# A change to a kernel

A Trainium2 kernel in Tile. Each change is traced through the code before it is run; then its result is given, and at the end why.

## The inputs

From the reference program:

~~~python
D_MODEL = 2048
BATCH = 1
SEQ = 512
DEPTH = 2
MIX_WIDTH = D_MODEL
EPS = 1e-6
BLOCK = 128
NEG = -1e30
SWA_WIDTH = MIX_WIDTH // 2
SWA_HEAD_DIM = 64
SWA_Q_HEADS = SWA_WIDTH // SWA_HEAD_DIM
SWA_KV_HEADS = 2
SWA_GROUP = SWA_Q_HEADS // SWA_KV_HEADS
WINDOW = 128
MLA_WIDTH = MIX_WIDTH - SWA_WIDTH
MLA_V_DIM = 128
MLA_HEADS = MLA_WIDTH // MLA_V_DIM
MLA_NOPE_DIM = 128
MLA_ROPE_DIM = 64
MLA_QK_DIM = MLA_NOPE_DIM + MLA_ROPE_DIM
Q_LORA_RANK = 384
KV_LORA_RANK = 256
ROPE_THETA = 10000.0
A_Q = SWA_Q_HEADS * SWA_HEAD_DIM
A_KV = SWA_KV_HEADS * SWA_HEAD_DIM
A_GATE = SWA_WIDTH
B_GATE = MLA_WIDTH
IN_WIDTH = A_Q + 2 * A_KV + A_GATE + Q_LORA_RANK + KV_LORA_RANK + MLA_ROPE_DIM + B_GATE
DEPTH_2 = 1
N_META = 16
SB_HEADS = 8
SB_HEAD_DIM = D_MODEL // 16
SB_WIDTH = SB_HEADS * SB_HEAD_DIM
POOL_WINDOWS = (2, 4, 8, 16)
POOL_GROUPS = len(POOL_WINDOWS)
POOL_WIDTH = D_MODEL // 2
POOL_GROUP_DIM = POOL_WIDTH // POOL_GROUPS
Q_BLOCK = 128
RMS_EPS = 1e-6
def setup_inputs(seed=0):
    out = dict(first_inputs(seed))
    for name, value in second_inputs(seed + 1).items():
        if name != "x":
            out[name + "_2"] = value
    return out
def setup_inputs(seed=0):
    import zlib
    import numpy as np
    out = dict(_drawn_inputs(seed))
    spreads = {}
    factors = {'attn_norm_g': 6.916,
     'swa_sinks': 3.745,
     'q_a_norm_g': 8.0,
     'kv_a_norm_g': 8.0,
     'meta_tokens_2': 4.388,
     'norm_gain_2': 5.622,
     'final_gain_2': 2.845}
    for name, (base, spread) in spreads.items():
        noise = np.random.default_rng([zlib.crc32(name.encode()), seed]).standard_normal(out[name].shape)
        drawn = base * np.exp(spread * noise) if base else spread * noise
        out[name] = __import__('jax').numpy.asarray(drawn.astype(out[name].dtype))
    for name, factor in factors.items():
        out[name] = (out[name] * factor).astype(out[name].dtype)
    return out
~~~

## The kernel

This version passes the check below. Parts that the changes do not touch are left out, as marked.

~~~python
import math
from collections import deque
from contextlib import ExitStack
import numpy as np
import concourse.bass as bass
import concourse.tile as tile
from concourse import mybir
from concourse.masks import make_identity
from concourse._compat import with_exitstack
F32 = mybir.dt.float32
F32R = mybir.dt.float32r
AF = mybir.ActivationFunctionType
ALU = mybir.AluOpType
AX = mybir.AxisListType
P = 128
S = 512
NB = S // P
DM = 2048
NC = DM // P
DEPTH = 2
EPS = 1e-6
NEG = -1e30
NM = 16
W = S + NM
HW_ = W // 2
NPAIR = 8
NHEAD = 8
SB = 8
MLA_SCALE = 192.0 ** -0.5
SB_SCALE = 128.0 ** -0.5
SLOPES = [2.0 ** (-8.0 * (h + 1) / 16.0) for h in range(16)]
POOL_W = (2, 4, 8, 16)
NSLOT = 77
WCOLS = 1024
V_ATTN_G = 0
V_QA_G = V_ATTN_G + DEPTH * NC
V_KV_G = V_QA_G + DEPTH * 3
V_FIN1 = V_KV_G + DEPTH * 2
V_NORM2 = V_FIN1 + NC
V_PSC = V_NORM2 + NC
V_FIN2 = V_PSC + 8
V_SINK = V_FIN2 + NC
V_N = V_SINK + DEPTH * 16
C_COS = 0
C_SIN = C_COS + S
C_DELTA = C_SIN + S
C_DIAG = C_DELTA + 256
C_MASKB = C_DIAG + P
C_NTRI = C_MASKB + S
C_NTRIM = C_NTRI + P
C_NONE = C_NTRIM + P
C_WIN = C_NONE + P
C_ROWM = C_WIN + 240
C_N = C_ROWM + 8
@with_exitstack
def trunk_kernel(ctx, tc, xT, w_in, w_qkv, w_out, w_in2, w_pool, w_aup, w_pup, w_out2, metaT, vec, cst, outT):
    nc = tc.nc
    const = ctx.enter_context(tc.tile_pool(name="const", bufs=1))
    slots = ctx.enter_context(tc.tile_pool(name="slots", bufs=NSLOT))
    wp = ctx.enter_context(tc.tile_pool(name="wp", bufs=2))
    small = ctx.enter_context(tc.tile_pool(name="small", bufs=4))
    psum = ctx.enter_context(tc.tile_pool(name="psum", bufs=1, space=bass.MemoryType.PSUM))
    nc.scalar.preload_act_table_set("natural_log_exp_and_others")
    def slot(name, dt=F32, cols=S):
        t = slots.tile([P, W], dt, tag="s", name=name)
        return t[:, :cols]
    def ps_mm(name, cols=S):
        return psum.tile([P, S], F32, tag="mm", name=name, bufs=3)[:, :cols]
    def ps_at(name, cols=S):
        return psum.tile([P, S], F32, tag="at", name=name, bufs=5)[:, :cols]
    def f32(t):
        return t.bitcast(F32)
    def tt(out, a, b, op):
        nc.vector.tensor_tensor(out, a, b, op)
    def stt(out, a, s, b, op0, op1):
        nc.vector.scalar_tensor_tensor(out, a, s, b, op0, op1)
    def act(out, x, func, bias=0.0, scale=1.0, accum_out=None):
        if accum_out is None:
            nc.scalar.activation(out, x, func, bias=bias, scale=scale)
        else:
            nc.scalar.activation(out, x, func, bias=bias, scale=scale, accum_out=accum_out)
    def split(src, name, cols=S, hi=None, lo=None):
        if hi is None:
            hi = slot(name + "h", F32R, cols)
            lo = slot(name + "l", F32R, cols)
        nc.scalar.copy(hi, src)
        tt(lo, src, f32(hi), ALU.subtract)
        return hi, lo
    def mm3(out, ah, al, bh, bl, start, stop):
        nc.tensor.matmul(out, ah, bh, start=start, stop=False)
        nc.tensor.matmul(out, ah, bl, start=False, stop=False)
        nc.tensor.matmul(out, al, bh, start=False, stop=stop)
    vecs = const.tile([P, V_N], F32, name="vecs")
    nc.sync.dma_start(vecs, vec)
    ident = const.tile([P, P], F32, name="ident")
    make_identity(nc, ident)
    ones = const.tile([P, P], F32, name="ones")
    nc.vector.memset(ones, 1.0)
    def vcol(i):
        return vecs[:, i:i + 1]
    wq = deque()
    wready = deque()
    def load_w():
        src, n = wq.popleft()
        raw = wp.tile([P, WCOLS], F32, tag="wr", name="wr", bufs=3)[:, :n]
        hi = wp.tile([P, WCOLS], F32R, tag="wh", name="wh")[:, :n]
        lo = wp.tile([P, WCOLS], F32R, tag="wl", name="wl")[:, :n]
        nc.sync.dma_start(raw, src)
        nc.scalar.copy(hi, raw)
        tt(lo, raw, f32(hi), ALU.subtract)
        wready.append((hi, lo))
    def next_w():
        while len(wready) < 2 and wq:
            load_w()
        return wready.popleft()
    def gemm(nu, nk, rhs, wide=False):
        if wide:
            ps = [ps_mm("mmA", HW_), ps_mm("mmB", HW_)]
            cuts = [slice(0, HW_), slice(HW_, W)]
        else:
            ps = [ps_mm("mm")]
            cuts = None
        n = nu * nk
        for u in range(nu):
            wh, wl = next_w()
            for h in range(len(ps)):
                for k in range(nk):
                    c = u * nk + k
                    bh, bl = rhs(c)
                    if wide:
                        bh, bl = bh[:, cuts[h]], bl[:, cuts[h]]
                    elif bh.shape[1] == W:
                        bh, bl = bh[:, NM:W], bl[:, NM:W]
                    sl = slice(k * P, (k + 1) * P)
                    mm3(ps[h], wh[:, sl], wl[:, sl], bh, bl, c == 0, c == n - 1)
            yield None
        yield ps if wide else ps[0]
    side = deque()
    def step_side(n=1):
        for _ in range(n):
            for g in list(side)[:2]:
                try:
                    next(g)
                except StopIteration:
                    side.remove(g)
    def flush_side():
        while side:
            step_side()
    def run_gemm(nu, nk, rhs, wide=False, steps=1):
        res = None
        for r in gemm(nu, nk, rhs, wide):
            if r is None:
                step_side(steps)
            else:
                res = r
        return res
    def rsqrt_of(out, msum, inv_d, n):
        m = slot("rs_m", F32, n)
        t = slot("rs_t", F32, n)
        nc.vector.tensor_scalar(m, msum, inv_d, EPS, op0=ALU.mult, op1=ALU.add)
        act(t, m, AF.Ln)
        act(out, t, AF.Exp, scale=-0.5)
        stt(t, out, -0.5, out, ALU.mult, ALU.mult)
        tt(t, t, m, ALU.mult)
        stt(out, t, 1.5, out, ALU.add, ALU.mult)
    def colsum(acc, n=S):
        ps = ps_at("csum", n)
        nc.tensor.matmul(ps, ones, acc, start=True, stop=True)
        return ps
    class SumSq:
        def __init__(self, name, cols=S):
            self.acc = None
            self.name = name
            self.cols = cols
        def add(self, x, n=None):
            q = slot(self.name + "q", F32, self.cols)
            act(q, x, AF.Square)
            if self.acc is None:
                self.acc = q
            else:
                nc.gpsimd.tensor_tensor(self.acc, self.acc, q, ALU.add)
    def gate_sigmoid(g, name):
        a = slot(name + "a")
        act(a, g, AF.Abs)
        act(a, a, AF.Exp, scale=-1.0)
        act(a, a, AF.Ln, bias=1.0)
        stt(a, g, 0.0, a, ALU.min, ALU.subtract)
        act(a, a, AF.Exp)
        return a
    def gate_silu(ps, r, name):
        g = slot(name + "g")
        tt(g, ps, r, ALU.mult)
        a = gate_sigmoid(g, name)
        tt(g, g, a, ALU.mult)
        return g
    cos_t = slot("cos_t")
    sin_t = slot("sin_t")
    delta_t = slot("delta_t", F32, 256)
    diag_raw = slot("diag_raw", F32, P)
    diag_r = slot("diag_r", F32R, P)
    ident_r = const.tile([P, P], F32R, name="ident_r")
    nc.vector.tensor_copy(ident_r, ident)
    def load_consts1():
        nc.sync.dma_start(cos_t, cst[:, C_COS:C_COS + S])
        nc.sync.dma_start(sin_t, cst[:, C_SIN:C_SIN + S])
        nc.sync.dma_start(delta_t, cst[:, C_DELTA:C_DELTA + 256])
        nc.sync.dma_start(diag_raw, cst[:, C_DIAG:C_DIAG + P])
        nc.vector.tensor_copy(diag_r, diag_raw)
    xd = [tc.dram_tile([P, NC, S], F32, name=f"xd{i}") for i in range(2)]
    def split_g(x, g, name):
        hi = slot(name + "h", F32R)
        lo = slot(name + "l", F32R)
        nc.scalar.mul(hi, x, g)
        stt(lo, x, g, f32(hi), ALU.mult, ALU.subtract)
        return hi, lo
    def swa_prep(kf, vf):
        kz = []
        for kv in range(2):
            h = slot(f"kz{kv}h", F32R)
            l = slot(f"kz{kv}l", F32R)
            on = slice(kv * 64, kv * 64 + 64)
            off = slice(64 - kv * 64, 128 - kv * 64)
            nc.gpsimd.memset(f32(h[off]), 0.0)
            nc.gpsimd.memset(f32(l[off]), 0.0)
            split(kf[on], "", hi=h[on], lo=l[on])
# ... lines 226 to 243 left out
    def swa_pair(i, qps, r, kz, vz, nsink, gate, ydst):
# ... lines 245 to 248 left out
        nm = small.tile([P, 8], F32, tag="nm", name="nm")
        rs = small.tile([P, 8], F32, tag="rs", name="rs")
        es = small.tile([P, 8], F32, tag="es", name="es")
# ... lines 252 to 313 left out
    def lora_norm(pss, gcol, name):
        sq = SumSq(name + "s")
        for t in pss:
            sq.add(t)
        cs = colsum(sq.acc)
        rc = slot(name + "r")
        rsqrt_of(rc, cs, 1.0 / (len(pss) * P), S)
        out = []
        for k, t in enumerate(pss):
            tt(t, t, rc, ALU.mult)
            out.append(split_g(t, vcol(gcol + k), f"{name}{k}"))
        return out
    def rope_of(ps, name):
        a = slot(name + "a")
        b = slot(name + "b")
        tt(a, ps, cos_t, ALU.mult)
        for q in range(4):
            src = slice(32 * q, 32 * q + 32)
            d = 32 * (q ^ 1)
            tt(b[d:d + 32], ps[src], sin_t[src], ALU.mult)
        tt(a, a, b, ALU.add)
        return a
    def mla_proj(cqn, ckvn):
        res = {}
        wh, wl = next_w()
        for hh in range(2):
            ps = ps_mm("qn")
            for k in range(3):
                sl = slice(hh * 384 + k * P, hh * 384 + (k + 1) * P)
                mm3(ps, wh[:, sl], wl[:, sl], *cqn[k], k == 0, k == 2)
            res["qn", hh] = split(ps, f"qn{hh}")
        kn_w = [(wh[:, 768:1024], wl[:, 768:1024])]
        ps = ps_mm("kn")
        for k in range(2):
            sl = slice(k * P, (k + 1) * P)
            mm3(ps, kn_w[0][0][:, sl], kn_w[0][1][:, sl], *ckvn[k], k == 0, k == 1)
        res["kn", 0] = split(ps, "kn0")
        step_side()
        wh, wl = next_w()
        ps = ps_mm("qr")
        for k in range(3):
            sl = slice(k * P, (k + 1) * P)
            mm3(ps, wh[:, sl], wl[:, sl], *cqn[k], k == 0, k == 2)
        qr = rope_of(ps, "qr")
        for hh in range(2):
            t = slot(f"qrs{hh}", F32R)
            on = slice(64 * hh, 64 * hh + 64)
            off = slice(64 - 64 * hh, 128 - 64 * hh)
            split(qr[on], "", hi=t[on], lo=t[off])
            res["qr", hh] = t
        ps = ps_mm("kn")
        for k in range(2):
            sl = slice(384 + k * P, 384 + (k + 1) * P)
            mm3(ps, wh[:, sl], wl[:, sl], *ckvn[k], k == 0, k == 1)
        res["kn", 1] = split(ps, "kn1")
        wh, wl = next_w()
        for bb in range(2):
            ps = ps_mm("v")
            for b2 in range(2):
                b = bb * 2 + b2
                ts = slice(b * P, (b + 1) * P)
                for k in range(2):
                    ch, cl = ckvn[k]
                    sl = slice(k * 256, (k + 1) * 256)
                    dst = ps[:, b2 * 256:(b2 + 1) * 256]
                    mm3(dst, ch[:, ts], cl[:, ts], wh[:, sl], wl[:, sl], k == 0, k == 1)
            res["v", bb] = split(ps, f"v{bb}")
        step_side()
        return res
    def mla_head(h, pr, kr, gate, ydst):
        hh = h % 2
        qh, ql = pr["qn", hh]
        kh, kl = pr["kn", hh]
        qr = pr["qr", hh]
        krh, krl = kr
        yield
        nm = small.tile([P, 4], F32, tag="nm4", name="nm4")
        rs = small.tile([P, 4], F32, tag="rs4", name="rs4")
        pts = []
        for i in range(NB):
            n = (i + 1) * P
            sc = ps_at("msc")
            qs = slice(i * P, n)
            nc.tensor.matmul(sc[:, :n], qh[:, qs], kh[:, :n], start=True, stop=False)
            nc.tensor.matmul(sc[:, :n], qh[:, qs], kl[:, :n], start=False, stop=False)
            nc.tensor.matmul(sc[:, :n], ql[:, qs], kh[:, :n], start=False, stop=False)
            nc.tensor.matmul(sc[:, :n], qr[:, qs], krh[:, :n], start=False, stop=False)
            nc.tensor.matmul(sc[:, i * P:n], ident_r, diag_r, start=False, stop=False)
            nc.tensor.matmul(sc[:, :n], qr[:, qs], krl[:, :n], start=False, stop=True)
            p = slot("mp")
            nc.vector.tensor_reduce(nm[:, i:i + 1], sc[:, :n], AX.X, ALU.max, negate=True)
            nc.vector.tensor_scalar(nm[:, i:i + 1], nm[:, i:i + 1], MLA_SCALE, None, op0=ALU.mult)
            act(p[:, :n], sc[:, :n], AF.Exp, bias=nm[:, i:i + 1], scale=MLA_SCALE, accum_out=rs[:, i:i + 1])
            nc.vector.reciprocal(rs[:, i:i + 1], rs[:, i:i + 1])
            nc.vector.tensor_scalar(p[:, :n], p[:, :n], rs[:, i:i + 1], None, op0=ALU.mult)
            pts.append(p)
            yield
        o = ps_at("mo")
        for js in ((0,), (1, 3), (2,)):
            tp = ps_at("mtp")
            off = 0
            offs = {}
            for j in js:
                offs[j] = off
                for i in range(j, NB):
                    nc.tensor.transpose(tp[:, off:off + P], pts[i][:, j * P:(j + 1) * P], ident)
                    off += P
            th = slot("mTh", F32R)
            tl = slot("mTl", F32R)
            split(tp[:, :off], "", hi=th[:, :off], lo=tl[:, :off])
            for j in js:
                vh, vl = pr["v", j // 2]
                vs = slice((j % 2) * 256 + hh * P, (j % 2) * 256 + hh * P + P)
                cs = slice(offs[j], offs[j] + (NB - j) * P)
                mm3(o[:, j * P:], vh[:, vs], vl[:, vs], th[:, cs], tl[:, cs], j == 0, j == 2)
            yield
        y = slot("yb")
        tt(y, o, gate, ALU.mult)
        ydst[h] = y
    seq1 = [("cq", 0), ("cq", 1), ("cq", 2), ("ckv", 0), ("ckv", 1), ("kr", 0)]
    for p in range(4):
        seq1 += [("gb", 2 * p), ("gb", 2 * p + 1), ("p", p)]
    seq1 += [("ka", 0), ("va", 0), ("qa", 0)]
    for i in range(1, NPAIR):
        seq1 += [("qa", i), ("ga", i - 1)]
    seq1 += [("ga", NPAIR - 1)]
    seq2 = []
    for hd in range(SB):
        seq2 += [("k", hd), ("q", hd), ("v", hd), ("ga", hd)]
    for g in range(4):
        seq2 += [("u", 2 * g), ("u", 2 * g + 1), ("gp", 2 * g), ("gp", 2 * g + 1), ("pw", g)]
    for j in range(NC):
        seq2 += [("ma", j), ("mp", j), ("au", j), ("pu", j)]
    def plan():
        for lay in range(DEPTH):
            t = 0
            for kind, i in seq1:
                if kind == "p":
                    wq.append((w_qkv[lay, i, :, 0:1024], 1024))
                    wq.append((w_qkv[lay, i, :, 1024:1664], 640))
                    wq.append((w_qkv[lay, i, :, 1664:2176], 512))
                else:
                    for u in range(2):
                        wq.append((w_in[lay, t, u], WCOLS))
                    t += 1
            for j in range(NC):
                for u in range(2):
                    wq.append((w_out[lay, j, u], WCOLS))
        t = 0
        for kind, i in seq2:
            if kind == "pw":
                wq.append((w_pool[i], 512))
            elif kind == "au":
                wq.append((w_aup[i], WCOLS))
            elif kind == "pu":
                wq.append((w_pup[i], WCOLS))
            else:
                for u in range(2):
                    wq.append((w_in2[t, u], WCOLS))
                t += 1
        for j in range(NC):
            for u in range(2):
                wq.append((w_out2[j, u], WCOLS))
    plan()
    def layer(lay, h, r, x_src, x_dst):
        nsink = small.tile([P, 16], F32, tag="nsink", name="nsink", bufs=2)
        nc.vector.tensor_scalar(nsink, vecs[:, V_SINK + 16 * lay:V_SINK + 16 * lay + 16], -1.0, None, op0=ALU.mult)
        def scaled(name):
            ps = run_gemm(2, 8, hget)
            t = slot(name)
            tt(t, ps, r, ALU.mult)
            return t
        hget = lambda c: h[c]
        y = [None] * NC
        gate = {}
        cq, ckv = [], []
        cqn = ckvn = kr = kz = vz = ka = None
        for kind, i in seq1:
            if kind == "cq":
                cq.append(scaled("cq"))
                if i == 2:
                    cqn = lora_norm(cq, V_QA_G + 3 * lay, "cqn")
            elif kind == "ckv":
                ckv.append(scaled("ckv"))
                if i == 1:
                    ckvn = lora_norm(ckv, V_KV_G + 2 * lay, "ckvn")
            elif kind == "kr":
                krf = scaled("krf")
                kr = split(rope_of(krf, "kr"), "krs")
            elif kind == "gb":
                gate["b", i] = gate_silu(run_gemm(2, 8, hget, steps=2), r, "gb")
            elif kind == "p":
                pr = mla_proj(cqn, ckvn)
                for hh in range(2):
                    side.append(mla_head(2 * i + hh, pr, kr, gate["b", 2 * i + hh], y))
            elif kind == "ka":
                ka = scaled("kaf")
            elif kind == "va":
                kz, vz = swa_prep(ka, scaled("vaf"))
            elif kind == "qa":
                ps = run_gemm(2, 8, hget, steps=2)
                side.append(swa_pair(i, ps, r, kz, vz, nsink, gate, y))
                step_side()
            elif kind == "ga":
                gate["a", i] = gate_silu(run_gemm(2, 8, hget, steps=2), r, "ga")
        ys = [None] * NC
        def yget(c):
            if ys[c] is None:
                ys[c] = split(y[c], f"y{c}")
                y[c] = None
            return ys[c]
        sq = SumSq("x")
        if lay == 0:
            outs = []
        else:
            sq2 = SumSq("xg")
        res = []
        for j in range(NC):
            xo = slot("xo")
            nc.sync.dma_start(xo, x_src[:, j, :])
            ps = None
            for g in gemm(2, 8, yget):
                if g is None:
                    flush_side()
                else:
                    ps = g
            xn = slot("xn")
            tt(xn, ps, xo, ALU.add)
            nc.sync.dma_start(x_dst[:, j, :], xn)
            sq.add(xn)
            if lay == 0:
                res.append(split_g(xn, vcol(V_ATTN_G + NC * (lay + 1) + j), "h"))
            else:
                xg = slot("xg")
                nc.vector.tensor_scalar(xg, xn, vcol(V_FIN1 + j), None, op0=ALU.mult)
                sq2.add(xg)
                g2 = vcol(V_NORM2 + j)
                hi = slot("Xh", F32R, W)
                lo = slot("Xl", F32R, W)
                nc.scalar.mul(hi[:, NM:], xg, g2)
                stt(lo[:, NM:], xg, g2, f32(hi)[:, NM:], ALU.mult, ALU.subtract)
                mt = metas[:, j * NM:(j + 1) * NM]
                nc.scalar.mul(hi[:, :NM], mt, g2)
                stt(lo[:, :NM], mt, g2, f32(hi)[:, :NM], ALU.mult, ALU.subtract)
                res.append((hi, lo))
        r1 = slot("r", F32, S)
        rsqrt_of(r1, colsum(sq.acc), 1.0 / DM, S)
        if lay == 0:
            return res, r1
        cs2 = colsum(sq2.acc)
        s = slot("sc2", F32, W)
        m = slot("m2")
        tt(m, cs2, r1, ALU.mult)
        tt(m, m, r1, ALU.mult)
        rsqrt_of(s[:, NM:], m, 1.0 / DM, S)
        tt(s[:, NM:], s[:, NM:], r1, ALU.mult)
        rsqrt_of(s[:, :NM], colsum(metasq, NM), 1.0 / DM, NM)
        return res, r1, s
    sq0 = SumSq("x0")
    h = []
    for c in range(NC):
        xs = slot("xs")
        nc.sync.dma_start(xs, xT[:, c, :])
        h.append(split_g(xs, vcol(V_ATTN_G + c), "h"))
        sq0.add(xs)
        if c == 1:
            load_w()
            load_w()
    load_consts1()
    r0 = slot("r")
    rsqrt_of(r0, colsum(sq0.acc), 1.0 / DM, S)
    h, r = layer(0, h, r0, xT, xd[0])
    metas = slot("metas", F32, NM * NC)
    nc.sync.dma_start(metas, metaT)
    mq = slot("mq", F32, NM * NC)
    act(mq, metas, AF.Square)
    metasq = slot("metasq", F32, NM)
    nc.vector.tensor_reduce(metasq, mq.rearrange("p (c t) -> p t c", t=NM), AX.X, ALU.add)
    X2, r1, sc2 = layer(1, h, r, xd[0], xd[1])
    h = r = r0 = None
    maskB = slot("maskB", F32R)
# ... lines 595 to 599 left out
    VM = slot("VM", F32, P)
    rowm = small.tile([P, 8], F32, tag="rowm", name="rowm", bufs=1)
# ... lines 602 to 609 left out
    RM = slot("RM")
    def mms(out, ah, al, bh, bl, start, stop):
        nc.tensor.matmul(out, ah, bh, start=start, stop=False, skip_group_check=True)
        nc.tensor.matmul(out, ah, bl, start=False, stop=False, skip_group_check=True)
        nc.tensor.matmul(out, al, bh, start=False, stop=stop, skip_group_check=True)
    def mm2(out, a, bh, bl, start, stop):
        nc.tensor.matmul(out, a, bh, start=start, stop=False, skip_group_check=True)
        nc.tensor.matmul(out, a, bl, start=False, stop=stop, skip_group_check=True)
    def softplus(z, name):
        t = slot(name, F32, z.shape[1])
        act(t, z, AF.Abs)
        act(t, t, AF.Exp, scale=-1.0)
        act(t, t, AF.Ln, bias=1.0)
        stt(t, z, 0.0, t, ALU.max, ALU.add)
        return t
    WHERE = {0: (0, 0), 1: (1, 0), 3: (1, 384), 2: (2, 0)}
    def sb_head(hd, q, k, v, o_raw):
        qh, ql = q
        kh, kl = k
        vh, vl = v
        zb = [ps_at("zA"), ps_at("zB"), ps_at("zC", 256)]
        def region(j, frm=None):
            frm = j if frm is None else frm
            bk, c0 = WHERE[j]
            return bk, slice(c0 + (frm - j) * P, c0 + (NB - j) * P)
        def ks(j):
            return slice(NM + j * P, NM + (j + 1) * P)
# ... lines 637 to 646 left out
        def sp(j, frm=None):
            bk, sl = region(j, frm)
            return spt[bk][0][:, sl], spt[bk][1][:, sl]
# ... lines 650 to 687 left out
        o_raw[hd] = orw
    def wide(ps, name):
        t = slot(name, F32, W)
        tt(t[:, :HW_], ps[0], sc2[:, :HW_], ALU.mult)
        tt(t[:, HW_:], ps[1], sc2[:, HW_:], ALU.mult)
        return t
    sr = sc2[:, NM:]
    def v_prep(hd, vf):
        nc.gpsimd.tensor_copy(VM[:, hd * NM:(hd + 1) * NM], vf[:, :NM])
        tp = ps_at("vt")
        for j in range(NB):
            nc.tensor.transpose(tp[:, j * P:(j + 1) * P], vf[:, NM + j * P:NM + (j + 1) * P], ident)
        return split(tp, "v")
# ... lines 701 to 704 left out
    def meta_final():
# ... lines 706 to 710 left out
        L = slot("Lm")
# ... lines 712 to 721 left out
        for hd in range(SB):
# ... lines 723 to 732 left out
    def pool_sums(uf, w):
        cur = uf
        n = 1
        lo_c = 0
        while n < w:
            lo_c += n
            t = slot("pl", F32, W)
            nc.gpsimd.tensor_tensor(t[:, lo_c:], cur[:, lo_c:], cur[:, lo_c - n:W - n], ALU.add)
            cur = t
            n *= 2
        d = slot("pd")
        stt(d, cur[:, NM:], 1.0 / w, uf[:, NM:], ALU.mult, ALU.subtract)
        return split(d, "pd")
    x2 = lambda c: X2[c]
    merged = tc.dram_tile([P, NC, S], F32, name="merged")
    qkv = {}
    pooled = {}
    sa = sp_ = ya = None
    for kind, i in seq2:
        if kind == "k":
            qkv["k"] = split(wide(run_gemm(2, 8, x2, True), "kf"), "k", W)
        elif kind == "q":
            t = slot("qf")
            stt(t, run_gemm(2, 8, x2), SB_SCALE, sr, ALU.mult, ALU.mult)
            qkv["q"] = split(t, "q")
        elif kind == "v":
            qkv["v"] = v_prep(i, wide(run_gemm(2, 8, x2, True), "vf"))
            side.append(sb_head(i, qkv["q"], qkv["k"], qkv["v"], o_raw))
            if i == SB - 1:
                side.append(meta_final())
        elif kind == "ga":
            gates["a", i] = gate_silu(run_gemm(2, 8, x2), sr, "ga")
        elif kind == "u":
            pooled[i] = pool_sums(wide(run_gemm(2, 8, x2, True), "uf"), POOL_W[i // 2])
        elif kind == "gp":
            gates["p", i] = gate_silu(run_gemm(2, 8, x2), sr, "gp")
# ... lines 769 to 781 left out
        elif kind in ("ma", "mp"):
            ps = run_gemm(2, 8, x2)
            t = slot("sg")
            tt(t, ps, sr, ALU.mult)
            t = gate_sigmoid(t, "sg")
            if kind == "ma":
                sa = t
            else:
                sp_ = t
        elif kind == "au":
            ya = slot("ym")
            tt(ya, run_gemm(1, 8, lambda c: oa[c]), sa, ALU.mult)
        elif kind == "pu":
            yp = slot("yp")
            tt(yp, run_gemm(1, 8, lambda c: op[c]), sp_, ALU.mult)
            nc.gpsimd.tensor_tensor(ya, ya, yp, ALU.add)
            nc.sync.dma_start(merged[:, i, :], ya)
    X2 = oa = op = None
    mg = []
    for c in range(NC):
        t = slot("mgr")
        nc.sync.dma_start(t, merged[:, c, :])
        mg.append(split(t, f"mg{c}"))
    sq3 = SumSq("o")
    outs = []
    for j in range(NC):
        hs = slot("hs")
        nc.sync.dma_start(hs, xd[1][:, j, :])
        stt(hs, hs, vcol(V_FIN1 + j), r1, ALU.mult, ALU.mult)
        ps = run_gemm(2, 8, lambda c: mg[c])
        tt(hs, ps, hs, ALU.add)
        sq3.add(hs)
        outs.append(hs)
    r3 = slot("r3")
    rsqrt_of(r3, colsum(sq3.acc), 1.0 / DM, S)
    for j in range(NC):
        stt(outs[j], outs[j], vcol(V_FIN2 + j), r3, ALU.mult, ALU.mult)
        nc.sync.dma_start(outT[:, j, :], outs[j])
def _consts():
    c = np.zeros((P, C_N), np.float32)
    pos = np.arange(S, dtype=np.float32)
    inv = (np.float32(10000.0) ** (-np.arange(0, 64, 2, dtype=np.float32) / np.float32(64))).astype(np.float32)
    ang = (inv[:, None] * pos[None, :]).astype(np.float32)
    cos, sin = np.cos(ang), np.sin(ang)
    c[:, C_COS:C_COS + S] = np.tile(cos, (4, 1))
    c[:, C_SIN:C_SIN + S] = np.concatenate([sin, -sin, sin, -sin], 0)
    q = np.arange(P)[:, None]
    k = np.arange(256)[None, :]
    d = P + q - k
    c[:, C_DELTA:C_DELTA + 256] = np.where((d >= 0) & (d < P), d, 1e30)
    k = np.arange(P)[None, :]
    c[:, C_DIAG:C_DIAG + P] = np.where(k > q, NEG, 0.0)
    strict = np.where(q >= k, NEG, 0.0)
    c[:, C_MASKB:C_MASKB + P] = strict
    c[:, C_MASKB + 384:C_MASKB + 512] = strict
    c[:, C_NTRI:C_NTRI + P] = np.where(q >= k, -1.0, 0.0)
    c[:, C_NTRIM:C_NTRIM + P] = np.where((q >= k) & (q // NM == k // NM), -1.0, 0.0)
    c[:, C_NONE:C_NONE + P] = -1.0
    c[:, C_WIN + 112:C_WIN + 128] = -1.0
    c[:, C_ROWM:C_ROWM + 8] = q // NM == np.arange(8)[None, :]
    return c
def _tiles(w, rows=None):
    K, M = w.shape
    nk = min(K // P, 8)
    a = w.reshape(K // (nk * P), nk, P, M // P, P).transpose(3, 0, 2, 1, 4)
    return a.reshape(M // P, K // (nk * P), P, nk * P)
def _cols(v):
    return np.asarray(v).reshape(-1, P).T
_PAIR = np.concatenate([np.r_[i * 64:(i + 1) * 64, (i + 8) * 64:(i + 9) * 64] for i in range(NPAIR)])
def _in_cols():
    qa, ka, va, ga, cq, ckv, kr, gb = np.cumsum([0, 1024, 128, 128, 1024, 384, 256, 64])
    r = np.arange
    cols = [cq + r(384), ckv + r(256), kr + r(64), kr + r(64), gb + r(1024), ka + r(128), va + r(128)]
    cols.append(qa + _PAIR[:P])
    for i in range(1, NPAIR):
        cols += [qa + _PAIR[i * P:(i + 1) * P], ga + _PAIR[(i - 1) * P:i * P]]
    cols.append(ga + _PAIR[7 * P:])
    return np.concatenate(cols)
def _in2_cols():
    q, k, v, ga, u, gp, ma, mp = np.cumsum([0, 1024, 1024, 1024, 1024, 1024, 1024, 2048])
    cols = []
    for h in range(SB):
        cols += [k + h * P, q + h * P, v + h * P, ga + h * P]
    for g in range(4):
        cols += [u + 2 * g * P, u + (2 * g + 1) * P, gp + 2 * g * P, gp + (2 * g + 1) * P]
    for j in range(NC):
        cols += [ma + j * P, mp + j * P]
    return np.concatenate([c + np.arange(P) for c in cols])
def _qkv_pack(wq, wkv):
    def kc(w):
        return w.reshape(-1, P, w.shape[1]).transpose(1, 0, 2).reshape(P, -1)
    out = []
    for p in range(4):
        h0, h1 = 2 * p, 2 * p + 1
        qn = [kc(wq[:, h * 192:h * 192 + 128]) for h in (h0, h1)]
        kn = [kc(wkv[:, h * 256:h * 256 + 128]) for h in (h0, h1)]
        qr = kc(np.concatenate([wq[:, h * 192 + 128:(h + 1) * 192] for h in (h0, h1)], 1))
        v = kc(np.concatenate([wkv[:, h * 256 + 128:(h + 1) * 256] for h in (h0, h1)], 1))
        out.append(np.concatenate([qn[0], qn[1], kn[0], qr, kn[1], v], 1))
    return np.stack(out)
def kernel(**inputs):
    import concourse.bacc as bacc
    from concourse.bass_utils import run_bass_kernel_spmd
    a = {k: np.asarray(v) for k, v in inputs.items()}
    in_cols = _in_cols()
# ... lines 887 to 890 left out
        "w_in": np.stack([_tiles(a["w_in"][l][:, in_cols]) for l in range(DEPTH)]),
        "w_qkv": np.stack([_qkv_pack(a["w_q_b"][l], a["w_kv_b"][l]) for l in range(DEPTH)]),
        "w_out": np.stack([_tiles(a["w_out"][l][out_rows]) for l in range(DEPTH)]),
# ... lines 894 to 897 left out
        "w_out2": _tiles(a["w_out_2"][0]),
# ... lines 899 to 906 left out
    for name, v in host.items():
        v = np.ascontiguousarray(v)
        arrays[f"in_{name}"] = v
        args.append(nc.dram_tensor(f"in_{name}", v.shape, F32, kind="ExternalInput").ap())
    out = nc.dram_tensor("out_0", (P, NC, S), F32, kind="ExternalOutput").ap()
# ... lines 912 to 917 left out
~~~

## The check

Each version is built for the chip and then run in the instruction-level simulator with its race detector on. The run must end, and the outputs must be finite and agree with the reference within bounds. A version can fail by a data race, a semaphore race, a deadlock, NaN or inf, wrong values, a read of memory that it has not written, or a refusal by the build. The simulator fills memory that was never written with NaN and refuses most reads of bytes that still belong to an earlier tile. Tile gives a tile its slot at its first write; tiles of one tag take their slots in the order in which the code first writes them, while other ready work may be reordered; a deadlock over slots is found when the kernel is built.

## Change 1, to the kernel above

~~~diff
--- before.py
+++ after.py
@@ -30,7 +30,27 @@
 SB_SCALE = 128.0 ** -0.5
 SLOPES = [2.0 ** (-8.0 * (h + 1) / 16.0) for h in range(16)]
 POOL_W = (2, 4, 8, 16)
+GRP = 3
 NSLOT = 77
+def _order1():
+    seq = [("cq", 0), ("cq", 1), ("cq", 2), ("ckv", 0), ("ckv", 1), ("kr", 0)]
+    for p in range(4):
+        seq += [("pa", p), ("gb", 2 * p), ("pb", p), ("pc", p), ("gb", 2 * p + 1)]
+    seq += [("ka", 0), ("va", 0), ("qa", 0)]
+    for i in range(1, NPAIR):
+        seq += [("qa", i), ("ga", i - 1)]
+    return seq + [("ga", NPAIR - 1)]
+def _order2():
+    seq = []
+    for hd in range(SB):
+        seq += [("k", hd), ("q", hd), ("v", hd), ("ga", hd)]
+    for g in range(4):
+        seq += [("u", 2 * g), ("u", 2 * g + 1), ("gp", 2 * g), ("gp", 2 * g + 1), ("pw", g)]
+    for j in range(NC):
+        seq += [("ma", j), ("mp", j), ("au", j), ("pu", j)]
+    return seq
+SEQ1 = _order1()
+SEQ2 = _order2()
 WCOLS = 1024
 V_ATTN_G = 0
 V_QA_G = V_ATTN_G + DEPTH * NC
@@ -65,9 +85,9 @@
         t = slots.tile([P, W], dt, tag="s", name=name)
         return t[:, :cols]
     def ps_mm(name, cols=S):
-        return psum.tile([P, S], F32, tag="mm", name=name, bufs=3)[:, :cols]
+        return psum.tile([P, S], F32, tag="mm", name=name, bufs=4)[:, :cols]
     def ps_at(name, cols=S):
-        return psum.tile([P, S], F32, tag="at", name=name, bufs=5)[:, :cols]
+        return psum.tile([P, S], F32, tag="at", name=name, bufs=4)[:, :cols]
     def f32(t):
         return t.bitcast(F32)
     def tt(out, a, b, op):
@@ -91,7 +111,7 @@
         nc.tensor.matmul(out, ah, bl, start=False, stop=False)
         nc.tensor.matmul(out, al, bh, start=False, stop=stop)
     vecs = const.tile([P, V_N], F32, name="vecs")
-    nc.sync.dma_start(vecs, vec)
+    nc.scalar.dma_start(vecs, vec)
     ident = const.tile([P, P], F32, name="ident")
     make_identity(nc, ident)
     ones = const.tile([P, P], F32, name="ones")
@@ -135,6 +155,21 @@
                     mm3(ps[h], wh[:, sl], wl[:, sl], bh, bl, c == 0, c == n - 1)
             yield None
         yield ps if wide else ps[0]
+    def gemm_group(nt, nu, nk, rhs):
+        ps = [ps_mm("mm") for _ in range(nt)]
+        n = nu * nk
+        for u in range(nu):
+            for t in range(nt):
+                wh, wl = next_w()
+                for k in range(nk):
+                    c = u * nk + k
+                    bh, bl = rhs(c)
+                    if bh.shape[1] == W:
+                        bh, bl = bh[:, NM:W], bl[:, NM:W]
+                    sl = slice(k * P, (k + 1) * P)
+                    mm3(ps[t], wh[:, sl], wl[:, sl], bh, bl, c == 0, c == n - 1)
+                yield None
+        yield ps
     side = deque()
     def step_side(n=1):
         for _ in range(n):
@@ -146,9 +181,9 @@
     def flush_side():
         while side:
             step_side()
-    def run_gemm(nu, nk, rhs, wide=False, steps=1):
+    def run_gemm(nu, nk, rhs, wide=False, steps=1, group=0):
         res = None
-        for r in gemm(nu, nk, rhs, wide):
+        for r in gemm_group(group, nu, nk, rhs) if group else gemm(nu, nk, rhs, wide):
             if r is None:
                 step_side(steps)
             else:
@@ -196,16 +231,14 @@
     cos_t = slot("cos_t")
     sin_t = slot("sin_t")
     delta_t = slot("delta_t", F32, 256)
-    diag_raw = slot("diag_raw", F32, P)
-    diag_r = slot("diag_r", F32R, P)
+    diag_t = slot("diag_t", F32, P)
     ident_r = const.tile([P, P], F32R, name="ident_r")
     nc.vector.tensor_copy(ident_r, ident)
     def load_consts1():
         nc.sync.dma_start(cos_t, cst[:, C_COS:C_COS + S])
         nc.sync.dma_start(sin_t, cst[:, C_SIN:C_SIN + S])
         nc.sync.dma_start(delta_t, cst[:, C_DELTA:C_DELTA + 256])
-        nc.sync.dma_start(diag_raw, cst[:, C_DIAG:C_DIAG + P])
-        nc.vector.tensor_copy(diag_r, diag_raw)
+        nc.sync.dma_start(diag_t, cst[:, C_DIAG:C_DIAG + P])
     xd = [tc.dram_tile([P, NC, S], F32, name=f"xd{i}") for i in range(2)]
     def split_g(x, g, name):
         hi = slot(name + "h", F32R)
@@ -333,8 +366,7 @@
             tt(b[d:d + 32], ps[src], sin_t[src], ALU.mult)
         tt(a, a, b, ALU.add)
         return a
-    def mla_proj(cqn, ckvn):
-        res = {}
+    def mla_proj_a(cqn, ckvn, res):
         wh, wl = next_w()
         for hh in range(2):
             ps = ps_mm("qn")
@@ -342,13 +374,12 @@
                 sl = slice(hh * 384 + k * P, hh * 384 + (k + 1) * P)
                 mm3(ps, wh[:, sl], wl[:, sl], *cqn[k], k == 0, k == 2)
             res["qn", hh] = split(ps, f"qn{hh}")
-        kn_w = [(wh[:, 768:1024], wl[:, 768:1024])]
         ps = ps_mm("kn")
         for k in range(2):
-            sl = slice(k * P, (k + 1) * P)
-            mm3(ps, kn_w[0][0][:, sl], kn_w[0][1][:, sl], *ckvn[k], k == 0, k == 1)
+            sl = slice(768 + k * P, 768 + (k + 1) * P)
+            mm3(ps, wh[:, sl], wl[:, sl], *ckvn[k], k == 0, k == 1)
         res["kn", 0] = split(ps, "kn0")
-        step_side()
+    def mla_proj_b(cqn, ckvn, res):
         wh, wl = next_w()
         ps = ps_mm("qr")
         for k in range(3):
@@ -366,6 +397,7 @@
             sl = slice(384 + k * P, 384 + (k + 1) * P)
             mm3(ps, wh[:, sl], wl[:, sl], *ckvn[k], k == 0, k == 1)
         res["kn", 1] = split(ps, "kn1")
+    def mla_proj_c(ckvn, res):
         wh, wl = next_w()
         for bb in range(2):
             ps = ps_mm("v")
@@ -378,8 +410,6 @@
                     dst = ps[:, b2 * 256:(b2 + 1) * 256]
                     mm3(dst, ch[:, ts], cl[:, ts], wh[:, sl], wl[:, sl], k == 0, k == 1)
             res["v", bb] = split(ps, f"v{bb}")
-        step_side()
-        return res
     def mla_head(h, pr, kr, gate, ydst):
         hh = h % 2
         qh, ql = pr["qn", hh]
@@ -398,9 +428,9 @@
             nc.tensor.matmul(sc[:, :n], qh[:, qs], kl[:, :n], start=False, stop=False)
             nc.tensor.matmul(sc[:, :n], ql[:, qs], kh[:, :n], start=False, stop=False)
             nc.tensor.matmul(sc[:, :n], qr[:, qs], krh[:, :n], start=False, stop=False)
-            nc.tensor.matmul(sc[:, i * P:n], ident_r, diag_r, start=False, stop=False)
             nc.tensor.matmul(sc[:, :n], qr[:, qs], krl[:, :n], start=False, stop=True)
             p = slot("mp")
+            tt(sc[:, i * P:n], sc[:, i * P:n], diag_t, ALU.add)
             nc.vector.tensor_reduce(nm[:, i:i + 1], sc[:, :n], AX.X, ALU.max, negate=True)
             nc.vector.tensor_scalar(nm[:, i:i + 1], nm[:, i:i + 1], MLA_SCALE, None, op0=ALU.mult)
             act(p[:, :n], sc[:, :n], AF.Exp, bias=nm[:, i:i + 1], scale=MLA_SCALE, accum_out=rs[:, i:i + 1])
@@ -427,40 +457,39 @@
                 cs = slice(offs[j], offs[j] + (NB - j) * P)
                 mm3(o[:, j * P:], vh[:, vs], vl[:, vs], th[:, cs], tl[:, cs], j == 0, j == 2)
             yield
+        while ("b", h) not in gate:
+            yield
         y = slot("yb")
-        tt(y, o, gate, ALU.mult)
+        tt(y, o, gate.pop(("b", h)), ALU.mult)
         ydst[h] = y
-    seq1 = [("cq", 0), ("cq", 1), ("cq", 2), ("ckv", 0), ("ckv", 1), ("kr", 0)]
-    for p in range(4):
-        seq1 += [("gb", 2 * p), ("gb", 2 * p + 1), ("p", p)]
-    seq1 += [("ka", 0), ("va", 0), ("qa", 0)]
-    for i in range(1, NPAIR):
-        seq1 += [("qa", i), ("ga", i - 1)]
-    seq1 += [("ga", NPAIR - 1)]
-    seq2 = []
-    for hd in range(SB):
-        seq2 += [("k", hd), ("q", hd), ("v", hd), ("ga", hd)]
-    for g in range(4):
-        seq2 += [("u", 2 * g), ("u", 2 * g + 1), ("gp", 2 * g), ("gp", 2 * g + 1), ("pw", g)]
-    for j in range(NC):
-        seq2 += [("ma", j), ("mp", j), ("au", j), ("pu", j)]
+    def grouped(w, t0, n):
+        for u in range(2):
+            for t in range(t0, t0 + n):
+                wq.append((w[t, u], WCOLS))
     def plan():
         for lay in range(DEPTH):
             t = 0
-            for kind, i in seq1:
-                if kind == "p":
+            for kind, i in SEQ1:
+                if kind == "pa":
                     wq.append((w_qkv[lay, i, :, 0:1024], 1024))
+                elif kind == "pb":
                     wq.append((w_qkv[lay, i, :, 1024:1664], 640))
+                elif kind == "pc":
                     wq.append((w_qkv[lay, i, :, 1664:2176], 512))
+                elif kind == "cq":
+                    if i == 0:
+                        grouped(w_in[lay], 0, GRP)
+                    t += 1
                 else:
                     for u in range(2):
                         wq.append((w_in[lay, t, u], WCOLS))
                     t += 1
-            for j in range(NC):
+            grouped(w_out[lay], 0, GRP)
+            for j in range(GRP, NC):
                 for u in range(2):
                     wq.append((w_out[lay, j, u], WCOLS))
         t = 0
-        for kind, i in seq2:
+        for kind, i in SEQ2:
             if kind == "pw":
                 wq.append((w_pool[i], 512))
             elif kind == "au":
@@ -471,7 +500,8 @@
                 for u in range(2):
                     wq.append((w_in2[t, u], WCOLS))
                 t += 1
-        for j in range(NC):
+        grouped(w_out2, 0, GRP)
+        for j in range(GRP, NC):
             for u in range(2):
                 wq.append((w_out2[j, u], WCOLS))
     plan()
@@ -486,12 +516,16 @@
         hget = lambda c: h[c]
         y = [None] * NC
         gate = {}
+        proj = {}
         cq, ckv = [], []
         cqn = ckvn = kr = kz = vz = ka = None
-        for kind, i in seq1:
+        for kind, i in SEQ1:
             if kind == "cq":
-                cq.append(scaled("cq"))
-                if i == 2:
+                if i == 0:
+                    for ps in run_gemm(2, 8, hget, group=GRP):
+                        t = slot("cq")
+                        tt(t, ps, r, ALU.mult)
+                        cq.append(t)
                     cqn = lora_norm(cq, V_QA_G + 3 * lay, "cqn")
             elif kind == "ckv":
                 ckv.append(scaled("ckv"))
@@ -502,10 +536,18 @@
                 kr = split(rope_of(krf, "kr"), "krs")
             elif kind == "gb":
                 gate["b", i] = gate_silu(run_gemm(2, 8, hget, steps=2), r, "gb")
-            elif kind == "p":
-                pr = mla_proj(cqn, ckvn)
+            elif kind == "pa":
+                proj[i] = {}
+                mla_proj_a(cqn, ckvn, proj[i])
+                step_side()
+            elif kind == "pb":
+                mla_proj_b(cqn, ckvn, proj[i])
+                step_side()
+            elif kind == "pc":
+                pr = proj.pop(i)
+                mla_proj_c(ckvn, pr)
                 for hh in range(2):
-                    side.append(mla_head(2 * i + hh, pr, kr, gate["b", 2 * i + hh], y))
+                    side.append(mla_head(2 * i + hh, pr, kr, gate, y))
             elif kind == "ka":
                 ka = scaled("kaf")
             elif kind == "va":
@@ -528,15 +570,24 @@
         else:
             sq2 = SumSq("xg")
         res = []
+        def tiles_of(rhs):
+            n = 0
+            for g in gemm_group(GRP, 2, 8, rhs):
+                if g is None:
+                    n += 1
+                    if n == GRP:
+                        flush_side()
+                    elif n < GRP:
+                        step_side(2)
+                else:
+                    yield from g
+            for j in range(GRP, NC):
+                yield run_gemm(2, 8, rhs)
+        pst = tiles_of(yget)
         for j in range(NC):
             xo = slot("xo")
             nc.sync.dma_start(xo, x_src[:, j, :])
-            ps = None
-            for g in gemm(2, 8, yget):
-                if g is None:
-                    flush_side()
-                else:
-                    ps = g
+            ps = next(pst)
             xn = slot("xn")
             tt(xn, ps, xo, ALU.add)
             nc.sync.dma_start(x_dst[:, j, :], xn)
@@ -571,14 +622,16 @@
         return res, r1, s
     sq0 = SumSq("x0")
     h = []
+    xs = []
     for c in range(NC):
-        xs = slot("xs")
-        nc.sync.dma_start(xs, xT[:, c, :])
-        h.append(split_g(xs, vcol(V_ATTN_G + c), "h"))
-        sq0.add(xs)
-        if c == 1:
+        if c in (0, 2, 6):
             load_w()
-            load_w()
+        xs.append(slot("xs"))
+        nc.sync.dma_start(xs[c], xT[:, c, :])
+    for c in range(NC):
+        h.append(split_g(xs[c], vcol(V_ATTN_G + c), "h"))
+        sq0.add(xs[c])
+    xs = None
     load_consts1()
     r0 = slot("r")
     rsqrt_of(r0, colsum(sq0.acc), 1.0 / DM, S)
@@ -748,7 +801,7 @@
     qkv = {}
     pooled = {}
     sa = sp_ = ya = None
-    for kind, i in seq2:
+    for kind, i in SEQ2:
         if kind == "k":
             qkv["k"] = split(wide(run_gemm(2, 8, x2, True), "kf"), "k", W)
         elif kind == "q":
@@ -804,11 +857,13 @@
         mg.append(split(t, f"mg{c}"))
     sq3 = SumSq("o")
     outs = []
+    mget = lambda c: mg[c]
+    first3 = run_gemm(2, 8, mget, group=GRP)
     for j in range(NC):
         hs = slot("hs")
         nc.sync.dma_start(hs, xd[1][:, j, :])
         stt(hs, hs, vcol(V_FIN1 + j), r1, ALU.mult, ALU.mult)
-        ps = run_gemm(2, 8, lambda c: mg[c])
+        ps = first3[j] if j < GRP else run_gemm(2, 8, mget)
         tt(hs, ps, hs, ALU.add)
         sq3.add(hs)
         outs.append(hs)
@@ -849,24 +904,20 @@
     return np.asarray(v).reshape(-1, P).T
 _PAIR = np.concatenate([np.r_[i * 64:(i + 1) * 64, (i + 8) * 64:(i + 9) * 64] for i in range(NPAIR)])
 def _in_cols():
-    qa, ka, va, ga, cq, ckv, kr, gb = np.cumsum([0, 1024, 128, 128, 1024, 384, 256, 64])
-    r = np.arange
-    cols = [cq + r(384), ckv + r(256), kr + r(64), kr + r(64), gb + r(1024), ka + r(128), va + r(128)]
-    cols.append(qa + _PAIR[:P])
-    for i in range(1, NPAIR):
-        cols += [qa + _PAIR[i * P:(i + 1) * P], ga + _PAIR[(i - 1) * P:i * P]]
-    cols.append(ga + _PAIR[7 * P:])
+    base = dict(zip(("qa", "ka", "va", "ga", "cq", "ckv", "kr", "gb"), np.cumsum([0, 1024, 128, 128, 1024, 384, 256, 64])))
+    cols = []
+    for kind, i in SEQ1:
+        if kind in ("qa", "ga"):
+            cols.append(base[kind] + _PAIR[i * P:(i + 1) * P])
+        elif kind == "kr":
+            cols.append(base[kind] + np.arange(P) % 64)
+        elif kind in base:
+            cols.append(base[kind] + i * P + np.arange(P))
     return np.concatenate(cols)
 def _in2_cols():
-    q, k, v, ga, u, gp, ma, mp = np.cumsum([0, 1024, 1024, 1024, 1024, 1024, 1024, 2048])
-    cols = []
-    for h in range(SB):
-        cols += [k + h * P, q + h * P, v + h * P, ga + h * P]
-    for g in range(4):
-        cols += [u + 2 * g * P, u + (2 * g + 1) * P, gp + 2 * g * P, gp + (2 * g + 1) * P]
-    for j in range(NC):
-        cols += [ma + j * P, mp + j * P]
-    return np.concatenate([c + np.arange(P) for c in cols])
+    base = dict(zip(("q", "k", "v", "ga", "u", "gp", "ma", "mp"),
+                    np.cumsum([0, 1024, 1024, 1024, 1024, 1024, 1024, 2048])))
+    return np.concatenate([base[kind] + i * P + np.arange(P) for kind, i in SEQ2 if kind in base])
 def _qkv_pack(wq, wkv):
     def kc(w):
         return w.reshape(-1, P, w.shape[1]).transpose(1, 0, 2).reshape(P, -1)
~~~

### Trace

1. Hunks in order.
   - Header: `SEQ1`/`SEQ2` become module lists and the "p" item splits into `pa`, `pb`, `pc`. `GRP = 3`.
   - PSUM: tag "mm" 3→4 and tag "at" 5→4.
   - `vecs` loads from the scalar queue.
   - `gemm_group` is new: three open accumulations, with weights ordered u outer, t inner. `run_gemm` gains `group`.
   - `diag_raw`/`diag_r` become one slot `diag_t`. The mask matmul becomes a vector add into PSUM.
   - `mla_proj` is cut in three. `mla_head` waits for its gate and pops it.
   - `plan` is reordered for cq, w_out and w_out2. The layer output uses `tiles_of`.
   - Prologue: all 16 `xs` load first, with three `load_w` calls.
   - `first3` is used in the last GEMM. The host column builders follow the sequences.

2. PSUM space: 4 + 4 tiles of 512 fp32, one 2 KiB bank each, make 8 banks. The Trainium skill gives 8 per partition, so it fits exactly.

3. Does weight order match use? For cq, `grouped(w_in[lay], 0, GRP)` queues (t0,u0),(t1,u0),(t2,u0),(t0,u1),(t1,u1),(t2,u1). `gemm_group` runs `for u` then `for t`, which is the same order. Each cq item does `t += 1`, so ckv 0 starts at tile 3. In the loop only `i == 0` runs the group, and cq 1 and 2 consume nothing. For p=0 the queue holds pa, gb 0 twice, pb, pc, gb 1 twice, and the layer consumes them in that order. For w_out and w_out2, six grouped entries come first and then tiles 3..15 in pairs; `tiles_of` and `first3` match. Closed.

4. Host columns. Bases are qa 0, ka 1024, va 1152, ga 1280, cq 2304, ckv 2688, kr 2944, gb 3008. The kinds `pa`/`pb`/`pc` are not in `base`. kr uses `np.arange(P) % 64`, the old doubled 64 columns. qa and ga take `_PAIR` chunk i. In the second list pw, au and pu are skipped, and u with i=2g+1 gives u+(2g+1)P. Both results equal the old lists.

5. Accumulation groups in `gemm_group`: each t has its own "mm" tile, so a start clears only its own bank. c==0 occurs at u=0,k=0 and c==15 at u=1,k=7. Three open groups in three banks do not clear each other's bits. Three of four "mm" banks are held, leaving one, as a wide GEMM left one of three before.

6. Third prologue `load_w`: "wh" and "wl" have two slots. Does the third `nc.scalar.copy(hi, raw)` block everything? It waits for the first weight's release, which needs the first tile's matmuls. Those need h[0..7], written by `nc.scalar.mul` later in the code. These are under tag "s", whose order does not include "wh", and other ready work may be reordered. The raw tag has three slots, so its DMA goes out. The first matmuls run, the slot frees, and the third copy follows. The first `next_w` finds three ready and loads none; the third call loads the fourth. No cycle.

7. Prologue slots: 16 xs + 32 h + two squares = 50 of 77. The constants are first written afterwards. Every `xs[c]` is written by its DMA before `split_g`.

8. Mask: `tt(sc[:, i * P:n], sc[:, i * P:n], diag_t, ALU.add)` has one PSUM input and one SBUF input, with fp32 output. The Trainium skill's PSUM page permits one PSUM tensor input and 4-byte writes. It follows the matmul with `stop=True`, so no later matmul adds to it. `tensor_reduce` comes after it, and Tile tracks both dependencies. The value is -1e30 above the diagonal, finite. `diag_t` is loaded in `load_consts1`, before any head.

9. Gate wait: could a head spin for ever, or pop a missing key? Heads 2p and 2p+1 start after pc, when gate 2p exists. gb 2p+1 gives four nexts, and then its gate is stored. pa gives the fifth next and gb 2p+2 the sixth to ninth. The gate test falls on the ninth next (one initial yield, four scores, three transposes). For p=3 the remaining nexts come from ka, va and qa. Each pair ends before the next is appended, and all eight gates exist before `flush_side`.

10. "at" banks in MLA: with two heads in the transpose phase, each holds one `mo` and one `mtp`, four in all. Each `mtp` is freed by its split without needing a later bank. The score phase needs one per head. Progress holds.

11. "s" slots at the tight place, layer 1, p=2 into p=3. Base: h 32, r 1, four constants, cqn 6, ckvn 4, kr 2, metas and metasq 2 = 51. Add y 4, projections 14 and gate 4 for 70. Scores i=0..2 of two heads add 6: 76. Then gb 5 takes g (77), and a must wait. Is that a deadlock? The matmuls for i=3 come later in code but take only "at" banks, whose earlier tiles are released by work ahead of a. Those matmuls are the last readers of qn, kn and qr, freeing 10 slots. Then a and the six slots of pa proceed. After a's release: 51+4+4+6+2+6 = 73, and the two i=3 rows make 75. Head 4's mTh and mTl reach at most 77, and are freed by its mm3, so head 5 can take its own. No cycle. In p=3 cqn and ckvn die after pb and pc, which lowers the sum by 10.

12. Output loop: u=0 of all three tiles reads y[0..7], finished by step 9. n==3 calls `flush_side()` before u=1 reads y[8..15]. `yield from g` hands out three banks, then `run_gemm` serves 3..15. Slot growth is nil, since cached splits are reused. `first3` is read at j<3 and its banks free in order.

13. `swa_pair` and `sb_head` are partly left out, so their use of four "at" banks cannot be counted. The printed `zb` takes three, leaving one; nothing printed shows more held together.

14. Forecast: a pass. The riskiest new demand is the slot peak of step 11, closed by the i=3 score matmuls, which need no "s" slot. The remaining doubt is the "at" tag at four banks under the unseen bodies, where a deadlock would show at build.

Verdict before the run: it passes the check (chance of passing: 80 in 100).

### Result

The version passed the check.

## Why change 1 passed

A near version deadlocked:

~~~text
DeadlockException: Deadlock detected!
Tile mp_7833 (needed by I-7836, InstActivation from kernel.py::82) is waiting for a slot of tag 's' of pool 'slots' (bufs=73); all of that tag's slots are held by ckvn0h_6477, ckvn0l_6478, ckvn1h_6482, ckvn1l_6483, cos_t_80, cqn0h_6320, cqn0l_6321, cqn1h_6325, cqn1l_6326, cqn2h_6330, cqn2l_6331, delta_t_82, diag_r_84, gbg_7424, gbg_7596, hh_5115, hh_5127, hh_5139, hh_5212, hh_5285, hh_5358, hh_5431, hh_5504, hh_5577, hh_5650, hh_5723, hh_5796, hh_5869, hh_5942, hh_6015, hh_6088, hl_5116, hl_5128, hl_5140, hl_5213, hl_5286, hl_5359, hl_5432, hl_5505, hl_5578, hl_5651, hl_5724, hl_5797, hl_5870, [cut]
[cut]
~~~

From that version to this one (the hunks that bear on the fault; 17 others are left out):

~~~diff
--- before.py
+++ after.py
@@ -32,5 +32,24 @@
 POOL_W = (2, 4, 8, 16)
 GRP = 3
-NSLOT = 73
+NSLOT = 77
+def _order1():
+    seq = [("cq", 0), ("cq", 1), ("cq", 2), ("ckv", 0), ("ckv", 1), ("kr", 0)]
+    for p in range(4):
+        seq += [("pa", p), ("gb", 2 * p), ("pb", p), ("pc", p), ("gb", 2 * p + 1)]
+    seq += [("ka", 0), ("va", 0), ("qa", 0)]
+    for i in range(1, NPAIR):
+        seq += [("qa", i), ("ga", i - 1)]
+    return seq + [("ga", NPAIR - 1)]
+def _order2():
+    seq = []
+    for hd in range(SB):
+        seq += [("k", hd), ("q", hd), ("v", hd), ("ga", hd)]
+    for g in range(4):
+        seq += [("u", 2 * g), ("u", 2 * g + 1), ("gp", 2 * g), ("gp", 2 * g + 1), ("pw", g)]
+    for j in range(NC):
+        seq += [("ma", j), ("mp", j), ("au", j), ("pu", j)]
+    return seq
+SEQ1 = _order1()
+SEQ2 = _order2()
 WCOLS = 1024
 V_ATTN_G = 0
@@ -444,21 +458,9 @@
                 mm3(o[:, j * P:], vh[:, vs], vl[:, vs], th[:, cs], tl[:, cs], j == 0, j == 2)
             yield
+        while ("b", h) not in gate:
+            yield
         y = slot("yb")
-        tt(y, o, gate, ALU.mult)
+        tt(y, o, gate.pop(("b", h)), ALU.mult)
         ydst[h] = y
-    seq1 = [("cq", 0), ("cq", 1), ("cq", 2), ("ckv", 0), ("ckv", 1), ("kr", 0)]
-    for p in range(4):
-        seq1 += [("gb", 2 * p), ("gb", 2 * p + 1), ("p", p)]
-    seq1 += [("ka", 0), ("va", 0), ("qa", 0)]
-    for i in range(1, NPAIR):
-        seq1 += [("qa", i), ("ga", i - 1)]
-    seq1 += [("ga", NPAIR - 1)]
-    seq2 = []
-    for hd in range(SB):
-        seq2 += [("k", hd), ("q", hd), ("v", hd), ("ga", hd)]
-    for g in range(4):
-        seq2 += [("u", 2 * g), ("u", 2 * g + 1), ("gp", 2 * g), ("gp", 2 * g + 1), ("pw", g)]
-    for j in range(NC):
-        seq2 += [("ma", j), ("mp", j), ("au", j), ("pu", j)]
     def grouped(w, t0, n):
         for u in range(2):
@@ -468,8 +470,10 @@
         for lay in range(DEPTH):
             t = 0
-            for kind, i in seq1:
-                if kind == "p":
+            for kind, i in SEQ1:
+                if kind == "pa":
                     wq.append((w_qkv[lay, i, :, 0:1024], 1024))
+                elif kind == "pb":
                     wq.append((w_qkv[lay, i, :, 1024:1664], 640))
+                elif kind == "pc":
                     wq.append((w_qkv[lay, i, :, 1664:2176], 512))
                 elif kind == "cq":
@@ -532,8 +537,16 @@
             elif kind == "gb":
                 gate["b", i] = gate_silu(run_gemm(2, 8, hget, steps=2), r, "gb")
-            elif kind == "p":
-                pr = mla_proj(cqn, ckvn)
+            elif kind == "pa":
+                proj[i] = {}
+                mla_proj_a(cqn, ckvn, proj[i])
+                step_side()
+            elif kind == "pb":
+                mla_proj_b(cqn, ckvn, proj[i])
+                step_side()
+            elif kind == "pc":
+                pr = proj.pop(i)
+                mla_proj_c(ckvn, pr)
                 for hh in range(2):
-                    side.append(mla_head(2 * i + hh, pr, kr, gate["b", 2 * i + hh], y))
+                    side.append(mla_head(2 * i + hh, pr, kr, gate, y))
             elif kind == "ka":
                 ka = scaled("kaf")
~~~

The tightest place that the printed lines let one count is tag "s" in layer 1 while two MLA heads hold score rows. With pair 2, long-lived tiles take 51 slots: 32 h, r, four constants, six cqn, four ckvn, two kr, metas and metasq. Four y and 14 projections make 69. The new order adds only gate 4 before the heads start: 70. Rows 0 to 2 of both heads make 76 and the next gate's `g` 77. Its `a` must wait, but the i=3 score matmuls need only "at" banks, and as last readers they free ten qn, kn and qr slots.

The near run shows the price of less room. It had `NSLOT = 73` and both gates before "p", passed straight to the head. Its message has an `mp` tile, needed by an InstActivation, waiting with `bufs=73`; cqn, ckvn, `gbg_7424` and `gbg_7596` are among the holders. Likely this is pair 2: 69 + 2 = 71, so four rows for i=0 and i=1 need 75. Without them the i=3 matmuls, which would free ten, are not reached. `NSLOT = 77` gives the room; the later second gate, with `while ("b", h) not in gate`, saves one more. By this count the same four rows would make 74 in the new order (not run). The rule, from message and code: a first write waits for a free slot.

On a chip. No chip run of this version is shown, and a pass in the simulator leaves that open.

The trace in hindsight. Step 11 decided it: 51 + 4 + 14 + 1 = 70, six rows 76, `g` 77, and ten slots freed by the i=3 matmuls all recount correctly. Step 9's nine nexts also recount: one initial yield, four scores, three transposes, then the gate test.

Step 13 rested on left-out lines of `swa_pair` and `sb_head`; the pass settles that four "at" banks suffice for the build and simulator. Step 12 relied on unseen writes of y by `swa_pair`, and step 6 on reordering around the third weight copy; the pass settles both there too.

To carry over. When a change moves which tiles are alive together in a tag shared by a whole kernel, count the holders at the busiest interleaving and name the instruction that frees slots without first needing one. Compare that count with `bufs`, here 77 against the near version's 73.
